# A change to a kernel

A Trainium2 kernel in raw Bass. Each change is traced through the code before it is run; then its result is given, and at the end why.

## The inputs

From the reference program:

~~~python
D_MODEL = 1024
BATCH = 1
SEQ = 512
DEPTH = 1
N_META = 16
EPS = 1e-6
POOL_WINDOWS = (2, 4, 8, 16)
N_POOL_GROUPS = 4
D_POOL = D_MODEL // 2
POOL_GROUP = D_POOL // N_POOL_GROUPS
N_HEADS = 8
D_LAT = D_MODEL // 8
N_IDX_HEADS = 8
D_IDX = 32
INDEX_SCALE = (N_IDX_HEADS ** -0.5) * (D_IDX ** -0.5)
ATTN_SCALE = D_LAT ** -0.5
Q_BLOCK = 128
TOP_K_MAX = 256
D_CONV = D_MODEL // 2
CONV_WIDTH = 3
N_BRANCH = 3
D_FF = -(-8 * D_MODEL // (3 * 256)) * 256
SPLITS = (D_POOL, N_HEADS * D_LAT, D_LAT, N_IDX_HEADS * D_IDX, D_IDX,
          N_IDX_HEADS, D_CONV, D_CONV, D_CONV, N_BRANCH * D_MODEL)
N_IN = sum(SPLITS)
PLE_DIM = 256
HEAD_DIM = 64
FOX_HEADS = 8
SB_HEADS = 8
FOX_WIDTH = FOX_HEADS * HEAD_DIM
SB_WIDTH = SB_HEADS * HEAD_DIM
D_FF_2 = 2816
FORGET_BIAS_INIT = 2.0
IN_SIZES = (FOX_WIDTH, FOX_WIDTH, FOX_WIDTH, FOX_HEADS, SB_WIDTH, SB_WIDTH, SB_WIDTH, D_MODEL, D_MODEL)
IN_WIDTH = 3 * FOX_WIDTH + FOX_HEADS + 3 * SB_WIDTH + 2 * D_MODEL
def setup_inputs(seed=0):
    out = dict(first_inputs(seed))
    for name, value in second_inputs(seed + 1).items():
        if name != "x":
            out[name + "_2"] = value
    return out
def setup_inputs(seed=0):
    import zlib
    import numpy as np
    out = dict(_drawn_inputs(seed))
    spreads = {}
    factors = {'b_gate': 8.0,
     'kv_norm_g': 3.856,
     'ffn1_norm_2': 2.801,
     'forget_bias_2': 45.992,
     'q_norm_2': 8.0,
     'k_norm_2': 8.0,
     'ffn2_norm_2': 3.363,
     'ple_norm_2': 54.576}
    for name, (base, spread) in spreads.items():
        noise = np.random.default_rng([zlib.crc32(name.encode()), seed]).standard_normal(out[name].shape)
        drawn = base * np.exp(spread * noise) if base else spread * noise
        out[name] = __import__('jax').numpy.asarray(drawn.astype(out[name].dtype))
    for name, factor in factors.items():
        out[name] = (out[name] * factor).astype(out[name].dtype)
    return out
~~~

## The kernel

This version passes the check below. Parts that the changes do not touch are left out, as marked.

~~~python
from contextlib import ExitStack
import concourse.bass as bass
from concourse import mybir
F32 = mybir.dt.float32
F32R = mybir.dt.float32r
ACT = mybir.ActivationFunctionType
ALU = mybir.AluOpType
AX = mybir.AxisListType
P = 128
D = 1024
DK = D // P
T = 512
# ... lines 13 to 16 left out
QB = T // P
# ... lines 18 to 20 left out
HEADS = 8
# ... lines 22 to 28 left out
HEAD_DIM = 64
DOWN_K = (8, 8, 6)
NEG = -1.0e30
UNITS = 4
# ... lines 33 to 64 left out
def col(t, n):
    return t[:, n:n + 1] if isinstance(n, int) else t[:, bass.ds(n, 1)]
def build(nc, I, out):
    with ExitStack() as ctx:
        def sb(name, shape, dt=F32):
            return ctx.enter_context(nc.sbuf_tensor(name, shape, dt))
        def sem(name):
            return ctx.enter_context(nc.semaphore(name))
        hT = sb("hT", [P, DK, TM])
        vec = sb("vec", [P, V_ROWS + DK])
        xh = sb("xh", [P, DK, ROW], F32R)
        xl = sb("xl", [P, DK, ROW], F32R)
        eps = sb("eps", [P, 1])
        m8 = sb("m8", [P, 8])
        raw = sb("raw", [P, 2, CH])
        whi = sb("whi", [P, 2, CH], F32R)
        wlo = sb("wlo", [P, 2, CH], F32R)
        rs = sb("rs", [P, TM])
        rt_start = (nc.sbuf_base + 31) // 32 * 32
        rt = sb("rt", [P, TM])
# ... lines 85 to 99 stand in the diff
        den = sb("den", [P, QB * HEADS])
        rden = sb("rden", [P, QB * HEADS])
        rtok = sb("rtok", [P, QB])
        fbias = sb("fbias", [8, 1])
        arena_cols = 27648
        lead = (128 - (nc.sbuf_base + 31) // 32 * 32) % 256 // 4
        if lead:
            sb("pad", [P, lead])
        start = (nc.sbuf_base + 31) // 32 * 32
        arena = sb("arena", [P, arena_cols])
        def at(name, off, shape, dt=F32):
            n = 1
            for s in shape[1:]:
                n *= s
            assert off + n <= arena_cols, name
            return nc.alloc_sbuf_tensor_at(name, shape, dt, offset=start + 4 * off)
        fh = at("fh", 0, [P, FK, T], F32R)
        fl = at("fl", FK * T, [P, FK, T], F32R)
        tmp = at("tmp", 2 * FK * T, [P, 4, T])
        ssh = at("ssh", 23552, [P, T], F32R)
# ... lines 120 to 124 left out
        cTl = nc.alloc_sbuf_tensor_at("cTl", [P, TM], F32R, offset=rt_start)
# ... lines 126 to 158 left out
        qF = at("qF", 0, [P, 4, T])
        kF = at("kF", 2048, [P, 4, T])
        qS = at("qS", 4096, [P, 4, T])
        kS = at("kS", 6144, [P, 4, T])
        yfh = at("yfh", 0, [P, 4, T], F32R)
        yfl = at("yfl", 2048, [P, 4, T], F32R)
        ysh = at("ysh", 4096, [P, 4, T], F32R)
        ysl = at("ysl", 6144, [P, 4, T], F32R)
        vF = at("vF", 8192, [P, QB, HEADS, P], F32R)
        qt1 = [at(f"qt1{z}", 12288 + 2048 * z, [P, T], F32R) for z in range(2)]
        qt2 = [at(f"qt2{z}", 12800 + 2048 * z, [P, T], F32R) for z in range(2)]
        kt1 = [at(f"kt1{z}", 13312 + 2048 * z, [P, T], F32R) for z in range(2)]
        kt2 = [at(f"kt2{z}", 13824 + 2048 * z, [P, T], F32R) for z in range(2)]
        vS = [at("vS0", 12288, [P, QB, 4, P], F32R), at("vS1", 16384, [P, QB, 4, P], F32R)]
        qs = at("qs", 18432, [P, 4, T])
        fpTh = at("fpTh", 18432, [P, QB, T], F32R)
        fpTl = at("fpTl", 20480, [P, QB, T], F32R)
        rtq = at("rtq", 22528, [P, 4, T])
        pu = at("pu", 22528, [P, UNITS, T])
# ... lines 178 to 190 stand in the diff
        m2h = at("m2h", 16384, [P, DK, T], F32R)
        m2l = at("m2l", 20480, [P, DK, T], F32R)
        sg = at("sg", 0, [P, DK, T])
        pTh = at("pTh", 4096, [P, 2, T], F32R)
        pTl = at("pTl", 5120, [P, 2, T], F32R)
        ptT = at("ptT", 7168, [P, 2, T])
        ps = ctx.enter_context(nc.psum_tensor("ps", [P, 8, 512], F32))
        raw_in = [sem("raw_in0"), sem("raw_in1")]
        raw_taken = sem("raw_taken")
        w_hi = sem("w_hi")
        w_lo = sem("w_lo")
        hi_part, lo_part = sem("hi_part"), sem("lo_part")
        tile_done = sem("tile_done")
        acc_free = sem("acc_free")
        consts, ones_done = sem("consts"), sem("ones_done")
        x_in = [sem(f"x_in{n}") for n in range(DK)]
        lat_in, lat_hi, lat_lo = [sem(f"lat_in{z}") for z in range(4)], sem("lat_hi"), sem("lat_lo")
        qi_in, qi_part_hi, qi_part_lo = sem("qi_in"), sem("qi_part_hi"), sem("qi_part_lo")
        vec_in, misc_in = sem("vec_in"), sem("misc_in")
        hq_ln = sem("hq_ln")
        sq_done, ssum_done, xh_done, x_split = sem("sq_done"), sem("ssum_done"), sem("xh_done"), sem("x_split")
        ss_done, rt_done, rs_done = sem("ss_done"), sem("rt_done"), sem("rs_done")
        dve_seq = sem("dve_seq")
        act_seq = sem("act_seq")
        ks_hi, ks_lo, qi_hi, qst_hi, qst_lo, wi_turned, wi_done = (
            sem("ks_hi"), sem("ks_lo"), sem("qi_hi"), sem("qst_hi"), sem("qst_lo"), sem("wi_turned"), sem("wi_done"))
        sc_zero = sem("sc_zero")
        edge_in = sem("edge_in")
        stk_zero, kw_in, stk_hi, stk_lo, kw_low = sem("stk_zero"), sem("kw_in"), sem("stk_hi"), sem("stk_lo"), sem("kw_low")
        ct_hi, ct_split, q_hi, q_split = sem("ct_hi"), sem("ct_split"), sem("q_hi"), sem("q_split")
        sum_split = sem("sum_split")
        hq_hi, hq_lo = sem("hq_hi"), sem("hq_lo")
        ks_dup, qst_dup = sem("ks_dup"), sem("qst_dup")
        s_ready, relu_done, score_acc = sem("s_ready"), sem("relu_done"), sem("score_acc")
        csq_done, css_done, crt_done, c_done, c_turned, ctok_done = (
            sem("csq_done"), sem("css_done"), sem("crt_done"), sem("c_done"), sem("c_turned"), sem("ctok_done"))
        pooled_done, mix_done, ah_done, a_split = sem("pooled_done"), sem("mix_done"), sem("ah_done"), sem("a_split")
        co_done, coh_done, co_split = sem("co_done"), sem("coh_done"), sem("co_split")
        sig_done, mul_done, m_done, mh_done, m_split = (
            sem("sig_done"), sem("mul_done"), sem("m_done"), sem("mh_done"), sem("m_split"))
        silu_done, h_done, h_hi, h_split = sem("silu_done"), sem("h_done"), sem("h_hi"), sem("h_split")
        xn_done, gain_done = sem("xn_done"), sem("gain_done")
        sq2_done, ssum2_done, ms2_done, rt2_done = sem("sq2_done"), sem("ssum2_done"), sem("ms2_done"), sem("rt2_done")
        units = ("lg_ready", "mx_done", "exp_done", "p_ready", "pt_ready", "pt_copy_a", "pt_copy_d", "pv_ready", "hi_done", "y_split")
        stacks = ("st_hi", "st_lo", "st_dup0", "st_dup1")
        att = {k: {n: sem(f"{k}_{n}") for n in names} for k, names in (
            ("dsa", units), ("fox", units + stacks + ("o_half", "y_sum")), ("sb", stacks))}
        hq_done, hq_ss, hq_rt, hq_out = sem("hq_done"), sem("hq_ss"), sem("hq_rt"), sem("hq_out")
        rtok_turned, rtok_done = sem("rtok_turned"), sem("rtok_done")
        fz_done, ft_done, f_done, f_hi, f_rows, f_lo = (
            sem("fz_done"), sem("ft_done"), sem("f_done"), sem("f_hi"), sem("f_rows"), sem("f_lo"))
# ... lines 242 to 289 left out
        def _(sp):
# ... lines 291 to 380 left out
            F, B = att["fox"], att["sb"]
# ... lines 382 to 384 left out
            sp.wait_ge(consts, 16)
# ... lines 386 to 389 left out
            for j in range(11):
                for third in range(6):
                    for n in STEPS[6 * j + third]:
# ... lines 393 to 395 left out
                        elif h is not None:
                            doubled(B, h - HEADS, sk1)
# ... lines 398 to 407 left out
                    square(C_O2 + j, wo2, i * (2 * CW) + CW * j, 2, i)
            ffn(2, I["ffn2_w_gate_2"][0].rearrange(kin, p=P), I["ffn2_w_up_2"][0].rearrange(kin, p=P),
                I["ffn2_w_down_2"][0].rearrange(kin, p=P))
            wg = I["w_ple_gate_2"][0].rearrange(kin, p=P)
            for j in range(4):
                square(C_PG + j, wg, CW * j)
                if j == 1:
                    sp.wait_ge(tile_done, 2 * C_PG)
                    sp.dma_start(ptT[:], I["p"].rearrange("(k p) t -> p k t", p=P)).then_inc(p_in, 16)
            wp = I["w_ple_proj_2"][0].rearrange(kin, p=P)
            s = slot(C_PP, 2, D)
            load(C_PP, [(s[:, 0:1], wp[:, 0:1]), (s[:, 1:2], wp[:, 1:2])])
            for n in range(DK - 1):
                sp.wait_ge(o_done, n + 1)
                sp.dma_start(out[P * n:P * n + P, :], hT[:, n, META:TM]).then_inc(o_out, 16)
            for z in range(2):
                sp.wait_ge(o_done, DK + z)
                sp.dma_start(out[P * (DK - 1):P * DK, CW * z:CW * z + CW],
                             hT[:, DK - 1, META + CW * z:META + CW * z + CW]).then_inc(o_out, 16)
# ... lines 427 to 441 stand in the diff
            def low(c, per=0, i=None):
                n = n_cols(c) // 4
                pool.wait_ge(w_hi, lin(c + 1, per, i))
                for part in range(4):
                    cs = slice(n * part, n * part + n)
                    ins = pool.tensor_tensor(wlo[:, c % 2, cs], raw[:, c % 2, cs], whi[:, c % 2, cs].bitcast(F32), ALU.subtract)
                ins.then_inc(w_lo, 1)
            def run(c0, c1, body):
                with pool.Fori(0, (c1 - c0) // body) as i:
                    for j in range(body):
                        low(c0 + j, body, i)
            piece = 2 * P
            pool.wait_ge(consts, 9)
            for z in range(4):
                if z < 3:
                    pool.wait_ge(lat_hi, z + 1)
                else:
                    pool.wait_ge(w_hi, C_LAT + 1)
                cs = slice(piece * z, piece * z + piece)
                pool.tensor_tensor(wlo[:, 0, cs], raw[:, 0, cs], whi[:, 0, cs].bitcast(F32),
# ... lines 462 to 474 left out
            pool.memset(sel[:], 0.0).then_inc(consts, 1)
            for z in range(2):
                pool.wait_ge(consts, 10 + z)
                pool.memset(kt2[z][far(z), :].bitcast(F32), 0.0).then_inc(consts, 1)
            for z, first in enumerate((0, 32, 64, 96)):
                pool.wait_ge(consts, 12 + z)
                pool.affine_select(out=sel[:], in_=sel[:], compare_op=ALU.not_equal, fill=1.0, base=-first,
                                   pattern=[[-1, HEADS], [0, P]], channel_multiplier=1).then_inc(consts, 1)
# ... lines 483 to 499 left out
            def low_of_part(c, part):
# ... lines 501 to 506 left out
                for z in range(2):
                    cs = slice(CW * k0 + half * z, CW * k0 + half * z + half)
                    ins = pool.tensor_tensor(wlo[:, c % 2, cs], raw[:, c % 2, cs], whi[:, c % 2, cs].bitcast(F32), ALU.subtract)
# ... lines 510 to 515 left out
            for z in range(2):
                pool.memset(sk2[z][far(z), :].bitcast(F32), 0.0).then_inc(st_zero, 1)
# ... lines 518 to 525 left out
            B = att["sb"]
            for j in range(14):
                c = C_SQ + j + 1
                for third in range(6):
                    for n in STEPS[6 * j + third]:
# ... lines 531 to 535 left out
                        elif h is not None:
                            stack_low(B, h - HEADS, qS, kS, sq1, sk1, sk2, *lowered(c, third))
# ... lines 538 to 546 left out
        def _(pe):
# ... lines 548 to 565 left out
            def chunk(c, hi, lo, per=0, i=None, X=None, full=(False, False), widths=(P, P), between=None, steps=None, ready=None):
# ... lines 567 to 569 left out
                for t in range(2):
                    if C_GB < c < C_WB or C_SQ <= c < C_MX:
                        pe.wait_ge(acc_free, 2 * (c - 1) + t + 1)
                    elif c >= 2:
# ... lines 574 to 661 left out
            def latent_sums():
                pe.wait_ge(consts, 9)
# ... lines 664 to 667 left out
                for q in range(QB):
                    mm = pe.transpose(ps[:, 1, HEADS * q:HEADS * q + HEADS], kw[D_IDX:KW, META + P * q:META + P * q + P],
                                      ident[D_IDX:KW, D_IDX:KW])
# ... lines 671 to 691 left out
            def turn_latents():
                pe.wait_ge(score_acc, len(SCORES))
                pe.wait_ge(c_done, 1)
                for q in range(QB):
                    pe.transpose(ps[:, 5, P * q:P * q + P], cT[:, P * q:P * q + P], ident[:])
                pe.transpose(ps[0:META, 7, 0:P], cT[:, T:TM], ident[:]).then_inc(c_turned, 1)
# ... lines 698 to 719 left out
            def attention(A, read, scores, key_tiles, value_piece, bank_left, extra=0):
# ... lines 721 to 724 left out
                def step(n):
# ... lines 726 to 738 left out
                    if n < QB * HEADS:
                        pe.wait_ge(A["p_ready"], n + 1)
# ... lines 741 to 757 left out
            def dsa_turn(n, q):
                src = pr[:, n % 2]
                for j in range(q + 1):
                    pe.transpose(ps[:, 5, P * j:P * j + P], src[:, P * j:P * j + P], ident[:])
                return pe.transpose(ps[0:META, 6, 0:P], src[:, P * (q + 1):P * (q + 1) + META], ident[:])
# ... lines 763 to 805 left out
            for q in range(QB):
                mm = pe.transpose(ps[:, 1, P * q:P * q + P], rs[:, META + P * q:META + P * q + P], ident[:])
# ... lines 808 to 846 left out
            F = att["fox"]
            B = att["sb"]
            def fox_scores(n):
                h, q = divmod(n, QB)
                w, z = P * (q + 1), h % 2
                b = 2 * (n % 2) + 1
                if q == 0:
                    pe.wait_ge(F["st_hi"], 2 * h + 2)
                    pe.wait_ge(F[f"st_dup{z}"], 48 * (h // 2) + 48)
                    pe.wait_ge(F["st_lo"], 2 * h + 2)
                pe.matmul(ps[:, b, 0:w], qt1[z][:, P * q:P * q + P], kt1[z][:, 0:w], start=True, stop=False, skip_group_check=True)
                pe.matmul(ps[:, b, 0:w], qt2[z][:, P * q:P * q + P], kt2[z][:, 0:w], start=False, stop=False, skip_group_check=True)
                return pe.matmul(ps[:, b, P * q:w], identr[:], causalr[:], start=False, stop=True, skip_group_check=True)
            def sb_scores(n):
                h, q = n // QB - HEADS, n % QB
                w, z = P * (q + 1), h % 2
                b = 2 * (n % 2) + 1
                if q == 0:
                    pe.wait_ge(st_zero, 2)
                    pe.wait_ge(B["st_hi"], 2 * h + 2)
# ... lines 867 to 876 stand in the diff
                o, v = ps[:, out_bank(h), P * j:T], values_of(h)
                if j == 0:
                    pe.wait_ge(F["pt_copy_a"], QB * (h + 1))
                    pe.wait_ge(F["pt_copy_d"], QB * (h + 1))
                    if h >= 2:
                        pe.wait_ge(F["y_sum"], h - 1)
                pe.matmul(o, v[:, j, :], fpTh[:, j, P * j:T], start=j == 0, stop=False)
                pe.matmul(o, v[:, j, :], fpTl[:, j, P * j:T], start=False, stop=j == QB - 1).then_inc(F["pv_ready"], 1)
            def second_step(n):
                h, q = divmod(n, QB)
                if n + 2 < SCORED:
                    scores(n + 2)
                if n < SCORED:
                    if n >= 2:
                        pe.wait_ge(F["pt_copy_a"], n - 1)
                        pe.wait_ge(F["pt_copy_d"], n - 1)
                    pe.wait_ge(F["p_ready"], n + 1)
                    for j in range(q + 1):
                        mm = pe.transpose(ps[:, turn_bank(n), P * j:P * j + P], pu[:, n % UNITS, P * j:P * j + P], ident[:])
                    mm.then_inc(F["pt_ready"], 1)
# ... lines 897 to 938 left out
        def _(act):
            act.dma_start(vec[:, 0:V_ROWS], I["vec"]).then_inc(vec_in, 16)
            act.preload_act_table_set("sqrt_and_others")
            def high(c, per=0, i=None):
# ... lines 943 to 946 left out
                act.activation(whi[:, c % 2, 0:n], raw[:, c % 2, 0:n], ACT.Copy).then_inc(w_hi, 1)
            def gained(n, gain, per=0, i=None, lo=META):
                nn = lin(n, per, i)
                act.activation(one(xh, nn)[:, lo:TM], one(hT, nn)[:, lo:TM], ACT.Copy,
                               scale=col(vec, lin(gain + n, per, i))).then_inc(xh_done, 1)
# ... lines 952 to 956 left out
            def feed(S, n, gain, per=0, i=None):
# ... lines 958 to 962 left out
                if S == 2:
                    act.activation(sq2, one(hT, lin(n, per, i))[:, META:TM], ACT.Square,
                                   scale=col(vec, lin(V_FIN + n, per, i))).then_inc(sq2_done, 1)
            def root(S):
                act.wait_ge(ss_done, S + 1)
                if S == 0:
                    act.activation(rt[:, 0:HALF], ps[:, 5, 0:HALF], ACT.Sqrt, bias=eps[:], scale=1.0 / D)
                    act.activation(rt[:, HALF:TM], ps[:, 7, 0:HALF], ACT.Sqrt, bias=eps[:], scale=1.0 / D).then_inc(rt_done, 1)
                else:
                    c = {1: C_F[0], 2: C_F[1], 3: C_FQ, 4: C_F[2], 5: C_PG}[S]
                    act.activation(rt[:, META:TM], ps[:, bank(c + 1, 0) + 1, :], ACT.Sqrt,
                                   bias=eps[:], scale=1.0 / D).then_inc(rt_done, 1)
            def ffn(f, S, gain):
                c = C_F[f]
                def up(c, n, per=0, i=None):
# ... lines 978 to 981 left out
                    act.activation(one(fh, lin(n, per, i)), tmp[:, 3, :], ACT.Copy).then_inc(h_hi, 1)
                root(S)
                if f == 1:
                    act.wait_ge(ms2_done, 1)
                    act.activation(rt[:, META:TM], ssum2, ACT.Sqrt, bias=eps[:], scale=1.0 / D).then_inc(rt2_done, 1)
# ... lines 987 to 1009 left out
            for n in range(DK):
                if n % 2 == 0:
                    z = n // 2
                    act.wait_ge(lat_in[z], 16)
                    act.activation(whi[:, 0, piece * z:piece * z + piece], raw[:, 0, piece * z:piece * z + piece],
                                   ACT.Copy).then_inc(lat_hi if z < 3 else w_hi, 1)
# ... lines 1016 to 1021 left out
            act.activation(stk[:, :, 0:KW], raw[:, 0, DK * P:DK * (P + KW)].rearrange("p (k n) -> p k n", k=DK),
                           ACT.Copy).then_inc(stk_hi, 1)
            for z in range(4):
                if z == 0:
                    act.wait_ge(qi_in, 16)
                elif z == 2:
                    act.wait_ge(raw_in[1], 32)
                cs = slice(CH // 4 * z, CH // 4 * z + CH // 4)
                act.activation(whi[:, 1, cs], raw[:, 1, cs], ACT.Copy).then_inc(qi_part_hi if z < 3 else w_hi, 1)
# ... lines 1031 to 1039 left out
            act.activation(kw[:].rearrange("p (z t) -> p z t", z=2), ps[64:64 + KW, b:b + 2, 0:HALF], ACT.Copy).then_inc(kw_low, 1)
            act.wait_ge(acc_free, 2 * C_LAT + 2)
            act.activation(sq[:], cl[:], ACT.Square).then_inc(csq_done, 1)
            act.activation(kst[0:D_IDX, :], kw[0:D_IDX, :], ACT.Copy).then_inc(ks_hi, 1)
            high(C_QI + 2)
            act.wait_ge(acc_free, 2 * C_QI + 2)
            act.activation(qih[:], qiT[:], ACT.Copy).then_inc(qi_hi, 1)
            for g in range(4):
                act.activation(qst[0:D_IDX, g:HEADS:4, :],
                               qiT[D_IDX * g:D_IDX * g + D_IDX, :, :], ACT.Copy).then_inc(qst_hi, 1)
            act.wait_ge(css_done, 1)
            act.wait_ge(rs_done, 1)
            act.activation(rt[:, 0:HALF], ps[:, 5, 0:HALF], ACT.Sqrt, bias=eps[:], scale=1.0 / D_LAT)
            act.activation(rt[:, HALF:TM], ps[:, 7, 0:HALF], ACT.Sqrt, bias=eps[:], scale=1.0 / D_LAT).then_inc(crt_done, 1)
            high(C_Q + 2)
            def high_quarter(c, z):
# ... lines 1056 to 1059 left out
                ins = act.activation(whi[:, c % 2, cs], raw[:, c % 2, cs], ACT.Copy)
# ... lines 1061 to 1071 left out
            act.activation(ctok[:, 0:QB, :].rearrange("p q d -> p (q d)"), ps[:, 5, :], ACT.Copy).then_inc(ctok_done, 1)
            act.activation(ctok[0:META, QB, :], ps[0:META, 7, 0:P], ACT.Copy).then_inc(ctok_done, 1)
# ... lines 1074 to 1078 left out
            for g in range(2):
                act.wait_ge(co_done, g + 1)
                act.activation(coh[:, g, :], co[:], ACT.Copy).then_inc(coh_done, 1)
            for g in range(4):
                act.wait_ge(mix_done, g + 1)
                act.activation(ah[:, g, :], ps[:, 2 * g + 1, :], ACT.Copy, scale=col(vec, V_PS + g)).then_inc(ah_done, 1)
            high(C_CB + 3)
            for g in range(2, 4):
                act.wait_ge(co_done, g + 1)
                act.activation(coh[:, g, :], co[:], ACT.Copy).then_inc(coh_done, 1)
            def gate(c, kind, q, bias, per, i):
                for t in range(2):
# ... lines 1091 to 1093 left out
                    act.activation(g, g, ACT.Sigmoid, **b).then_inc(sig_done, 1)
            act.wait_ge(c_done, 1)
            act.activation(cTh[:], cT[:], ACT.Copy).then_inc(ct_hi, 1)
# ... lines 1097 to 1105 left out
            def probabilities(A, n, src, dst):
                act.wait_ge(A["mx_done"], n + 1)
                act.activation(dst, src, ACT.Exp, bias=nmx[:, n:n + 1], scale=-1.0,
                               accum_out=den[:, n:n + 1]).then_inc(A["exp_done"], 1)
            def copy_turned(A, n, bank_no, turned, heads_kept):
# ... lines 1111 to 1116 left out
                act.activation(turned[:, 0:q + 1, P * q:P * q + P],
                               ps[:, bank_no, 0:P * (q + 1)].rearrange("p (j t) -> p j t", j=q + 1),
                               ACT.Copy).then_inc(A["pt_copy_a"], 1)
            A = att["dsa"]
            act.preload_act_table_set("exp_and_others")
            def query_high(h):
                act.activation(qh[:, h, P:T], qT[:, h, P:T], ACT.Copy).then_inc(q_hi, 1)
# ... lines 1124 to 1131 left out
            for slot in range(4 * 2 * DK):
                n = DSA_STEPS.get(slot)
                if n is not None:
                    if n % QB == QB - 1 and n >= QB:
                        h = n // QB - 1
                        act.wait_ge(A["pv_ready"], QB * (h + 1))
                        act.activation(ath[:, h, :], ps[:, 7, :], ACT.Copy).then_inc(A["hi_done"], 1)
# ... lines 1139 to 1146 left out
            def merged(hi, n, t, buf, m0, per, i):
                act.wait_ge(m_done, lin(m0 + n, per, i))
                act.activation(one(hi, lin(n - 1, per, i)), buf, ACT.Copy).then_inc(mh_done, 1)
            act.preload_act_table_set("sigmoid_and_others")
            act.wait_ge(acc_free, 2 * C_WB)
            with act.Fori(0, 2) as i:
                for q in range(2):
                    for t in range(2):
                        g = one(gb, lin(2 * q + t, 4, i))
                        act.activation(g, g, ACT.Sigmoid, bias=col(vec, lin(V_BG + DK + 2 * q + t, 4, i))).then_inc(sig_done, 1)
# ... lines 1157 to 1164 left out
            def high_parts(c):
                act.wait_ge(raw_in[c % 2], raw_level(c, 0, None))
                act.wait_ge(tile_done, 2 * (c - 1))
                for z in range(4):
                    cs = slice(CH // 4 * z, CH // 4 * z + CH // 4)
                    act.activation(whi[:, c % 2, cs], raw[:, c % 2, cs], ACT.Copy).then_inc(qi_part_hi if z < 3 else w_hi, 1)
            def head_root(n):
                act.wait_ge(hq_ss, n + 1)
                act.activation(rtq[:, n % 4, :], ps[:, 5 + 2 * (n % 2), :], ACT.Ln, bias=eps[:],
                               scale=1.0 / HEAD_DIM).then_inc(hq_ln, 1)
                act.wait_ge(hq_ln, n + 1)
                act.activation(rtq[:, n % 4, :], rtq[:, n % 4, :], ACT.Exp, scale=-0.5).then_inc(hq_rt, 1)
            def head_square(n, c):
# ... lines 1178 to 1184 left out
                act.activation(hqh[:, n % 2, :], rtq[:, n % 4, :], ACT.Copy).then_inc(hq_hi, 1)
# ... lines 1186 to 1202 left out
            act.activation(ft[:], ft[:], ACT.Exp, scale=-1.0).then_inc(act_seq, 1)
# ... lines 1204 to 1206 left out
            act.activation(fFs[:], fF[:], ACT.Copy).then_inc(f_hi, 1)
            act.wait_ge(consts, 16)
            for z in range(2):
                act.activation(kt2[z][far(z).start:far(z).start + HEADS, :], fF[:], ACT.Copy).then_inc(f_rows, 1)
            def values_high(c, t, v, j):
                act.wait_ge(tile_done, 2 * c + t + 1)
                for z in range(2):
                    q = 2 * t + z
                    ins = act.activation(v[:, q, j:j + 4, 0:HEAD_DIM],
                                         ps[:, bank(c, t), CW * z:CW * z + CW].rearrange("p (h d) -> p h d", h=4),
                                         ACT.Copy, scale=rtok[:, q:q + 1])
                ins.then_inc(v_hi, 1)
            def stack_high(A, h, q, k, q1, k1, read=None):
# ... lines 1220 to 1223 left out
                act.activation(q1[z][r, :], q[r, h // 2, :], ACT.Copy).then_inc(A["st_hi"], 1)
                act.activation(k1[z][r, :], k[r, h // 2, :], ACT.Copy).then_inc(A["st_hi"], 1)
# ... lines 1226 to 1228 left out
            stack_high(F, 1, qF, kF, qt1, kt1)
            act.wait_ge(rtok_done, 1)
            for j in range(2):
                for t in range(2):
                    values_high(C_FV + j, t, vF, 4 * j)
            def high_part(c, part):
                k0, k1 = part_rows(part)
                if part == 0:
                    act.wait_ge(raw_in[c % 2], raw_level(c, 0, None))
                    act.wait_ge(tile_done, 2 * (c - 1))
                act.activation(whi[:, c % 2, CW * k0:CW * k1], raw[:, c % 2, CW * k0:CW * k1],
                               ACT.Copy).then_inc(hi_part if part < 2 else w_hi, 1)
            def fox_unit(n):
                w = P * (n % QB + 1)
                if n >= UNITS:
                    act.wait_ge(F["pt_ready"], n - UNITS + 1)
                act.wait_ge(F["lg_ready"], n + 1)
                probabilities(F, n, ps[:, 2 * (n % 2) + 1, 0:w], pu[:, n % UNITS, 0:w])
            def stick_unit(n):
# ... lines 1248 to 1257 stand in the diff
            def second_step(n):
                h, q = divmod(n, QB)
                if n < SCORED:
                    copy_turned(F, n, turn_bank(n), fpTh, 1)
                if n + 2 < QB * HEADS:
                    fox_unit(n + 2)
                elif n + 2 < SCORED:
                    if n + 2 == QB * HEADS:
                        act.preload_act_table_set("sigmoid_and_others")
                    stick_unit(n + 2)
                if n % (2 * QB) == QB and n > QB:
                    pair_high(n // (2 * QB) - 1)
                if q == QB - 1 and h >= 1:
                    act.wait_ge(F["pv_ready"], QB * h)
                    if h >= 2:
                        act.wait_ge(F["y_sum"], h - 1)
                    act.activation(yhalf[0:HEAD_DIM, :], ps[HEAD_DIM:P, out_bank(h - 1), :], ACT.Copy).then_inc(F["o_half"], 1)
                s = stacked_at(n)
                if s is not None and s < HEADS:
                    stack_high(F, s, qF, kF, qt1, kt1, QB * (s - 1))
                elif s is not None:
# ... lines 1279 to 1281 left out
                    stack_high(B, s - HEADS, qS, kS, sq1, sk1, QB * (s - 1))
            fox_unit(0)
            fox_unit(1)
            B = att["sb"]
# ... lines 1286 to 1297 left out
            with act.Fori(0, 2) as i:
                for q in range(2):
                    for kind in range(2):
                        for t in range(2):
                            g = one(gates, lin(DK * kind + 2 * q + t, 4, i))
                            act.activation(g, g, ACT.Sigmoid).then_inc(sig_done, 1)
# ... lines 1304 to 1309 left out
            for j in range(4):
# ... lines 1311 to 1313 left out
                for t in range(2):
                    act.wait_ge(acc_free, 2 * c + t + 1)
                    act.activation(sg[:, 2 * j + t, :], sg[:, 2 * j + t, :], ACT.Sigmoid).then_inc(sig_done, 1)
                if j == 1:
                    for k in range(2):
                        act.wait_ge(p_in, 16)
                        act.activation(pTh[:, k, :], ptT[:, k, :], ACT.Copy).then_inc(ph_done, 1)
        @block.vector
        def _(dve):
            steps = [0]
            def link(ins):
                ins.then_inc(dve_seq, 1)
                steps[0] += 1
                dve.wait_ge(dve_seq, steps[0])
# ... lines 1328 to 1333 left out
            def split(X, n, gain, per=0, i=None, lo=META):
                nn = lin(n, per, i)
                dve.wait_ge(xh_done, lin(DK * X + n + 1, per, i))
                stt(one(xl, nn)[:, lo:TM], one(hT, nn)[:, lo:TM], col(vec, lin(gain + n, per, i)),
                    one(xh, nn)[:, lo:TM].bitcast(F32), ALU.mult, ALU.subtract).then_inc(x_split, 1)
# ... lines 1339 to 1354 left out
            def split_sums(S):
                r = ssum[:, META:TM]
                link(dve.tensor_copy(ssh[:], r))
                dve.tensor_tensor(ssl[:], r, ssh[:].bitcast(F32), ALU.subtract).then_inc(sum_split, 1)
            def closing_root():
                r = ssum[:, META:TM]
                dve.wait_ge(rt_done, 3)
                link(dve.reciprocal(r, rt[:, META:TM]))
                link(dve.tensor_tensor(ssum2, r, r, ALU.mult))
                dve.tensor_tensor(ssum2, ssum2, ps[:, bank(C_F[1] + 1, 1) + 1, :], ALU.mult).then_inc(ms2_done, 1)
                dve.wait_ge(rt2_done, 1)
                link(dve.reciprocal(rsx, rt[:, META:TM]))
                dve.tensor_tensor(rsx, rsx, r, ALU.mult).then_inc(rs_done, 1)
# ... lines 1368 to 1372 left out
            def scaled(o, c, t, per=0, i=None):
                done(c, t, per, i)
                dve.tensor_tensor(o, ps[0:o.shape[0], bank(c, t), :], rsx[0:o.shape[0]], ALU.mult).then_inc(acc_free, 1)
            def scaled_full(o, c, t):
                done(c, t)
                m, b = o.shape[0], bank(c, t)
                dve.tensor_tensor(o.rearrange("p (z t) -> p z t", z=2), ps[0:m, b:b + 2, 0:HALF], rs2[0:m],
                                  ALU.mult).then_inc(acc_free, 1)
            def update(n, b, factor, inc, per=0, i=None):
                x = one(hT, lin(n, per, i))[:, META:TM]
                stt(x, ps[:, b, :], factor, x, ALU.mult, ALU.add).then_inc(acc_free, inc)
            def ffn(f, S, factor, gain):
# ... lines 1385 to 1389 left out
                with dve.Fori(0, FK // 2) as i:
                    for j in range(2):
# ... lines 1392 to 1396 left out
                        dve.tensor_tensor(tmp[:, 3, :], tmp[:, 1, :], tmp[:, 2, :], ALU.mult).then_inc(h_done, 1)
# ... lines 1398 to 1402 left out
                if f == 1:
                    for n in range(DK):
                        x = hT[:, n, META:TM]
                        stt(x, x, vec[:, V_FIN + n:V_FIN + n + 1], ssum[:, META:TM], ALU.mult, ALU.mult).then_inc(xn_done, 1)
# ... lines 1407 to 1438 left out
            dve.tensor_tensor(vec[:, V_FP:V_FP + DK], vec[:, V_FIN:V_FIN + DK], vec[:, V_F1:V_F1 + DK], ALU.mult).then_inc(gain_done, 1)
# ... lines 1440 to 1460 left out
            link(dve.tensor_tensor(k2, ps[0:KW, b:b + 2, 0:HALF], k2, ALU.add))
            dve.tensor_tensor(kw[:], kw[:], rs[0:KW], ALU.mult).then_inc(acc_free, 1)
            dve.wait_ge(acc_free, 2 * C_LAT + 2)
            dve.wait_ge(ks_hi, 1)
            dve.tensor_tensor(kst[2 * D_IDX:3 * D_IDX, :], kw[0:D_IDX, :], kst[0:D_IDX, :].bitcast(F32), ALU.subtract).then_inc(ks_lo, 1)
            for t in range(2):
                scaled(qiT[:, t, :], C_QI, t)
            dve.wait_ge(acc_free, 2 * C_QI + 2)
            dve.wait_ge(qi_hi, 1)
            for g in range(4):
                r = slice(D_IDX * g, D_IDX * g + D_IDX)
                dve.tensor_tensor(qst[D_IDX:2 * D_IDX, g:HEADS:4, :], qiT[r, :, :], qih[r, :, :].bitcast(F32),
                                  ALU.subtract).then_inc(qst_lo, 1)
            def query(c, t):
                done(c, t)
                stt(qT[:, 2 * (c - C_Q) + t, :], ps[:, bank(c, t), :], ATTN_SCALE, rsx, ALU.mult, ALU.mult).then_inc(acc_free, 1)
            query(C_Q, 0)
            dve.wait_ge(wi_turned, 1)
            dve.tensor_scalar(wi[:].rearrange("p q h -> p (q h)"), ps[:, 1, 0:QB * HEADS], INDEX_SCALE, None,
                              ALU.mult).then_inc(wi_done, 1)
            dve.wait_ge(wi_done, 1)
            query(C_Q, 1)
# ... lines 1483 to 1489 stand in the diff
                r, a = ps[:, score_bank(n), 0:k1 - k0], sc[:, q, k0:k1]
                dve.wait_ge(relu_done, n + 1)
                if n:
                    dve.wait_ge(score_acc, n)
                stt(a, r, wi[:, q, h:h + 1], a, ALU.mult, ALU.add).then_inc(score_acc, 1)
            def search():
                for q in range(QB):
                    dve.wait_ge(score_acc, max(n for n in range(len(SCORES)) if SCORES[n][0] == q) + 1)
                    w = META + P * (q + 1)
                    s, diag = sc[:, q, 0:w], sc[:, q, w - P:w]
                    link(stt(diag, causal[:], -TAKEN / -NEG, diag, ALU.mult, ALU.add))
                    for _ in range(TOP_K // 8):
                        link(dve.max(m8[:], s))
                        link(dve.match_replace(s, m8[:], s, TAKEN))
                        yield
                    link(dve.tensor_scalar(s, s, TAKEN, NEG, ALU.not_equal, ALU.mult))
                    link(dve.tensor_tensor(diag, diag, causal[:], ALU.add))
                    yield
            steps_of_search = search()
# ... lines 1509 to 1517 left out
            link(dve.reciprocal(rc[:], rt[:]))
            stt(cT[:], cl[:], vec[:, V_KV:V_KV + 1], rc[:], ALU.mult, ALU.mult).then_inc(c_done, 1)
            def pool_group(g):
# ... lines 1521 to 1523 left out
                for d in range(g + 1):
                    sh, lo = 1 << d, (2 << d) - 1
                    nxt = win[:, d % 2, :]
                    link(dve.tensor_tensor(nxt[:, lo:TM], cur[:, lo:TM], cur[:, lo - sh:TM - sh], ALU.add))
                    cur = nxt
                stt(pooled[:, g, :], cur[:, META:TM], 1.0 / (2 << g), u[:, g, META:TM], ALU.mult, ALU.subtract).then_inc(pooled_done, 1)
# ... lines 1530 to 1541 left out
            for j in range(2):
                for t in range(2):
                    scaled_full(cv[t], C_CU + j, t)
                for t in range(2):
                    g = 2 * j + t
                    dve.wait_ge(acc_free, 2 * (C_CU + j) + t + 1)
                    link(dve.tensor_tensor(cv[t], cv[t], cc[:, g, :], ALU.mult))
                    link(dve.tensor_scalar(cy[:, g, :], cv[t][:, META - 2:TM - 2], vec[:, V_CW + g:V_CW + g + 1], None, ALU.mult))
                    for r in (1, 2):
                        w = V_CW + 4 * r + g
                        link(stt(cy[:, g, :], cv[t][:, META - 2 + r:TM - 2 + r], vec[:, w:w + 1], cy[:, g, :], ALU.mult, ALU.add))
                some_search(5 - 3 * j)
            def gated_conv(c):
                for t in range(2):
# ... lines 1556 to 1560 left out
                    dve.tensor_tensor(co[:], co[:], cy[:, g, :], ALU.mult).then_inc(co_done, 1)
# ... lines 1562 to 1565 left out
            for g in range(4):
                dve.wait_ge(ah_done, g + 1)
                stt(al[:, g, :], ps[:, 2 * g + 1, :], vec[:, V_PS + g:V_PS + g + 1], ah[:, g, :].bitcast(F32),
                    ALU.mult, ALU.subtract).then_inc(a_split, 1)
# ... lines 1570 to 1573 left out
            for i in range(2):
                for q in range(2):
# ... lines 1576 to 1580 left out
                    for t in range(2):
# ... lines 1582 to 1584 left out
                        dve.tensor_tensor(tmp[:, t, :], tmp[:, t, :], ps[:, b, :], ALU.mult).then_inc(mul_done, 1)
                        dve.tensor_tensor(tmp[:, 2 + t, :], tmp[:, 2 + t, :], ps[:, b + 1, :], ALU.mult).then_inc(acc_free, 1)
# ... lines 1587 to 1592 left out
            def normalise(A, n, probs):
                dve.wait_ge(A["exp_done"], n + 1)
                link(dve.reciprocal(rden[:, n:n + 1], den[:, n:n + 1]))
                dve.tensor_scalar(probs, probs, rden[:, n:n + 1], None, ALU.mult).then_inc(A["p_ready"], 1)
            A = att["dsa"]
            def dsa_unit(n):
# ... lines 1599 to 1605 left out
                if n >= 2:
                    dve.wait_ge(A["exp_done"], n - 1)
# ... lines 1608 to 1624 left out
            for j in range(1, QB):
                link(dve.memset(pT[:, j, seen_from(j):P * j], 0.0))
# ... lines 1627 to 1655 left out
            with dve.Fori(0, 2) as i:
                for n in range(4):
# ... lines 1658 to 1661 left out
                    dve.tensor_tensor(g, g, ps[:, bank(c, t), :], ALU.mult).then_inc(acc_free, 1)
# ... lines 1663 to 1674 left out
            def head_normed(n):
# ... lines 1676 to 1678 left out
                if n < 4:
                    link(dve.tensor_scalar(r, r, -(HEAD_DIM ** -0.5), None, ALU.mult))
                stt(dst[:, n % 4, :], qs[:, n % 4, :], vec[:, g:g + 1], r, ALU.mult, ALU.mult).then_inc(hq_out, 1)
# ... lines 1682 to 1697 left out
            dve.tensor_tensor(fz[:], ps[0:HEADS, bank(C_FL, 0), :], rsx[0:HEADS], ALU.mult).then_inc(acc_free, 2)
# ... lines 1699 to 1704 left out
            link(stt(fz[:], fz[:], 0.0, ft[:], ALU.min, ALU.subtract))
            dve.wait_ge(consts, 12)
            dve.tensor_tensor_scan(fF[:], fz[:], fz[:], 0.0, ALU.add, ALU.bypass).then_inc(f_done, 1)
# ... lines 1708 to 1713 left out
            def values_low(c, t, v, j, level):
                dve.wait_ge(v_hi, level)
                for z in range(2):
                    q = 2 * t + z
                    ins = stt(v[:, q, j:j + 4, HEAD_DIM:P], ps[:, bank(c, t), CW * z:CW * z + CW].rearrange("p (h d) -> p h d", h=4),
                              rtok[:, q:q + 1], v[:, q, j:j + 4, 0:HEAD_DIM].bitcast(F32), ALU.mult, ALU.subtract)
                ins.then_inc(acc_free, 1)
            for j in range(2):
                for t in range(2):
                    values_low(C_FV + j, t, vF, 4 * j, 2 * j + t + 1)
            F = att["fox"]
            def fox_least(n):
                w = P * (n % QB + 1)
                dve.wait_ge(F["lg_ready"], n + 1)
                dve.tensor_reduce(nmx[:, n:n + 1], ps[:, 2 * (n % 2) + 1, 0:w], AX.X, ALU.min).then_inc(F["mx_done"], 1)
            def fox_share(n):
                normalise(F, n, pu[:, n % UNITS, 0:P * (n % QB + 1)])
            def fox_low(n):
                q = n % QB
                hi, lo = (x[:, 0:q + 1, P * q:P * q + P] for x in (fpTh, fpTl))
                dve.wait_ge(F["pt_copy_a"], n + 1)
                dve.tensor_tensor(lo, ps[:, turn_bank(n), 0:P * (q + 1)].rearrange("p (j t) -> p j t", j=q + 1), hi.bitcast(F32),
                                  ALU.subtract).then_inc(F["pt_copy_d"], 1)
            def fox_sum(h):
                dve.wait_ge(F["o_half"], h + 1)
                if h % 2 == 0 and h:
                    dve.wait_ge(F["y_split"], h // 2)
# ... lines 1741 to 1749 stand in the diff
                    fox_least(n + 2)
                if n < SCORED:
                    fox_low(n)
                if n + 2 < QB * HEADS:
                    fox_share(n + 2)
                elif n + 2 < SCORED:
                    stick_share(n + 2)
                if n % QB == QB - 1 and n >= QB:
                    fox_sum(n // QB - 1)
            def sb_projection(c, t):
                if c < C_SK:
                    done(c, t)
                    stt(qS[:, 2 * (c - C_SQ) + t, :], ps[:, bank(c, t), :], HEAD_DIM ** -0.5, rsx,
                        ALU.mult, ALU.mult).then_inc(acc_free, 1)
                else:
                    scaled(kS[:, 2 * (c - C_SK) + t, :], c, t)
            for n in range(2):
                fox_least(n)
                fox_share(n)
# ... lines 1769 to 1779 left out
            with dve.Fori(0, 2) as i:
                for q in range(2):
                    c = C_MX + q
                    for t in range(2):
# ... lines 1784 to 1788 left out
                        dve.tensor_tensor(g, g, ps[:, b, :], ALU.mult).then_inc(mul_done, 1)
                        dve.tensor_tensor(g2, g2, ps[:, b + 1, :], ALU.mult).then_inc(acc_free, 1)
# ... lines 1791 to 1804 left out
            for n in range(DK):
                dve.wait_ge(tile_done, 2 * C_PP + n + 1)
                dve.wait_ge(sig_done, 40 + n + 1)
                for z, (b, cs) in enumerate(last_parts(n)):
# ... lines 1809 to 1811 left out
                    dve.tensor_tensor(g, g, ps[:, b, 0:cs.stop - cs.start], ALU.mult).then_inc(acc_free, 1)
# ... lines 1813 to 1843 left out
~~~

## The check

Each version is built for the chip and then run in the instruction-level simulator with its race detector on. The run must end, and the outputs must be finite and agree with the reference within bounds. A version can fail by a data race, a semaphore race, a deadlock, NaN or inf, wrong values, a read of memory that it has not written, or a refusal by the build. The simulator fills memory that was never written with NaN and refuses most reads of bytes that still belong to an earlier tile.

## Change 1, to the kernel above

~~~diff
--- before.py
+++ after.py
@@ -85,15 +85,14 @@
         sq = sb("sq", [P, TM])
         ssum_start = (nc.sbuf_base + 31) // 32 * 32
         ssum = sb("ssum", [P, TM])
-        ident = sb("ident", [P, P])
+        zone_start = (nc.sbuf_base + 31) // 32 * 32
+        zone = sb("zone", [P, 4 * P])
+        ident = nc.alloc_sbuf_tensor_at("ident", [P, P], F32, offset=zone_start + 4 * 3 * P)
         identr = sb("identr", [P, P], F32R)
         ones = sb("ones", [P, P], F32R)
         causalr = sb("causalr", [P, P], F32R)
-        strictr = sb("strictr", [P, P], F32R)
-        first_start = (nc.sbuf_base + 31) // 32 * 32
         onesblk = sb("onesblk", [P, P], F32R)
         causal = sb("causal", [P, P])
-        strict = sb("strict", [P, P])
         wi = sb("wi", [P, QB, HEADS])
         rest = sb("rest", [P, 3 * HEADS * QB])
         nmx = sb("nmx", [P, QB * HEADS])
@@ -178,13 +177,12 @@
         hqh = at("hqh", 20480, [P, 2, T], F32R)
         hql = at("hql", 21504, [P, 2, T], F32R)
         sel = at("sel", 24576, [P, HEADS, P])
-        rest_of = at("rest_of", 24576, [P, 2, T])
         fz = at("fz", 25600, [8, T])
         ft = at("ft", 26112, [8, T])
         fF = at("fF", 26624, [8, T])
         fFs = at("fFs", 27136, [8, T], F32R)
         sq1 = [at(f"sq1{z}", 25600 + 1536 * z, [P, T], F32R) for z in range(2)]
-        sk1 = [at("sk10", 26112, [P, T], F32R), nc.alloc_sbuf_tensor_at("sk11", [P, T], F32R, offset=first_start)]
+        sk1 = [at("sk10", 26112, [P, T], F32R), at("sk11", 15872, [P, T], F32R)]
         sk2 = [at("sk20", 26624, [P, T], F32R), nc.alloc_sbuf_tensor_at("sk21", [P, T], F32R, offset=ssum_start)]
         ysum, yhalf = rt[:, 0:T], sq[:, 0:T]
         gates = at("gates", 8192, [P, 2 * DK, T])
@@ -427,15 +425,15 @@
             sp.wait_ge(o_out, 16 * (DK + 1))
         @block.gpsimd
         def _(pool):
-            pool.memset(ident[:], 0.0).then_inc(consts, 1)
+            pool.memset(zone[:, 2 * P:4 * P], 0.0).then_inc(consts, 1)
             pool.memset(causal[:], 0.0).then_inc(consts, 1)
-            pool.memset(strict[:], 0.0).then_inc(consts, 1)
+            pool.memset(zone[:, P:2 * P], 0.0).then_inc(consts, 1)
             pool.memset(onesblk[:].bitcast(F32), 0.0).then_inc(consts, 1)
             pool.wait_ge(consts, 4)
             tri = dict(pattern=[[-1, P]], channel_multiplier=1)
             pool.affine_select(out=ident[:], in_=ident[:], compare_op=ALU.not_equal, fill=1.0, base=0, **tri).then_inc(consts, 1)
             pool.affine_select(out=causal[:], in_=causal[:], compare_op=ALU.is_ge, fill=NEG, base=0, **tri).then_inc(consts, 1)
-            pool.affine_select(out=strict[:], in_=strict[:], compare_op=ALU.is_ge, fill=NEG, base=-1, **tri).then_inc(consts, 1)
+            pool.memset(zone[:, 0:P], 0.0).then_inc(consts, 1)
             for z, o in enumerate((0, HEAD_DIM)):
                 pool.wait_ge(consts, 7 + z)
                 pool.memset(onesblk[o:o + HEAD_DIM, o:o + HEAD_DIM].bitcast(F32), 1.0).then_inc(consts, 1)
@@ -867,10 +865,11 @@
                     pe.wait_ge(B[f"st_dup{z}"], 16 * (h // 2) + 16)
                     pe.wait_ge(B["st_lo"], 2 * h + 2)
                 pe.matmul(ps[:, b, 0:w], sq1[z][:, P * q:P * q + P], sk1[z][:, 0:w], start=True, stop=False, skip_group_check=True)
-                pe.matmul(ps[:, b, 0:w], sq1[z][:, P * q:P * q + P], sk2[z][:, 0:w], start=False, stop=False, skip_group_check=True)
-                return pe.matmul(ps[:, b, P * q:w], identr[:], strictr[:], start=False, stop=True, skip_group_check=True)
+                return pe.matmul(ps[:, b, 0:w], sq1[z][:, P * q:P * q + P], sk2[z][:, 0:w], start=False, stop=True, skip_group_check=True)
             def scores(n):
-                if n >= 2:
+                if n >= QB * HEADS + 2:
+                    pe.wait_ge(F["p_ready"], n - 1)
+                elif n >= 2:
                     pe.wait_ge(F["exp_done"], n - 1)
                 (fox_scores if n < QB * HEADS else sb_scores)(n).then_inc(F["lg_ready"], 1)
             def value_piece(h, j):
@@ -1248,10 +1247,11 @@
                 w = P * (n % QB + 1)
                 z = ps[:, 2 * (n % 2) + 1, 0:w]
                 act.wait_ge(F["pt_ready"], n - UNITS + 1)
-                act.wait_ge(F["p_ready"], n - 1)
+                if n < QB * HEADS + UNITS:
+                    act.activation(pu[:, n % UNITS, w - 1:w], zone[:, 0:1], ACT.Copy)
                 act.wait_ge(F["lg_ready"], n + 1)
-                act.activation(pu[:, n % UNITS, 0:w], z, ACT.Sigmoid)
-                act.activation(rest_of[:, n % 2, 0:w], z, ACT.Sigmoid, scale=-1.0).then_inc(F["exp_done"], 1)
+                act.activation(pu[:, n % UNITS, 0:w - 1], z[:, 0:w - 1], ACT.Sigmoid)
+                act.activation(z, z, ACT.Sigmoid, scale=-1.0).then_inc(F["exp_done"], 1)
             def pair_high(i):
                 act.wait_ge(F["y_sum"], 2 * i + 2)
                 act.activation(outputs_of(i)[0], ysum, ACT.Copy).then_inc(F["hi_done"], 1)
@@ -1483,7 +1483,6 @@
             dve.wait_ge(consts, 9)
             dve.tensor_copy(identr[:], ident[:])
             dve.tensor_scalar(causalr[:], causal[:], -1.0, None, ALU.mult)
-            dve.tensor_copy(strictr[:], strict[:])
             dve.wait_ge(sc_zero, 1)
             def add_score(n):
                 q, h, k0, k1 = SCORES[n]
@@ -1741,9 +1740,9 @@
                 dve.tensor_tensor(ysum[near(h), :], ps[0:HEAD_DIM, out_bank(h), :], yhalf[0:HEAD_DIM, :], ALU.add).then_inc(F["y_sum"], 1)
             def stick_share(n):
                 w = P * (n % QB + 1)
-                p, rest = pu[:, n % UNITS, 0:w - 1], rest_of[:, n % 2, 0:w]
+                p, rest = pu[:, n % UNITS, 0:w - 1], ps[:, 2 * (n % 2) + 1, 0:w]
                 dve.wait_ge(F["exp_done"], n + 1)
-                link(dve.tensor_tensor_scan(rest[:, ::-1], rest[:, ::-1], rest[:, ::-1], 1.0, ALU.mult, ALU.bypass))
+                link(dve.tensor_tensor_scan(rest[:, ::-1], rest[:, ::-1], zone[:, 4 * P - w:4 * P][:, ::-1], 0.0, ALU.mult, ALU.max))
                 dve.tensor_tensor(p, p, rest[:, 1:w], ALU.mult).then_inc(F["p_ready"], 1)
             def second_step(n):
                 if n + 2 < QB * HEADS:
~~~

### Trace

1. The hunks, in order.
   - Allocation: `ident` moves into columns 384..511 of a new `zone` [P, 512]. `strictr`, `strict` and `first_start` go.
   - Arena: `rest_of` goes. `sk1[1]` moves to arena offset 15872.
   - Pool: memsets of `zone[:, 256:512]`, `zone[:, 128:256]` and `zone[:, 0:128]` replace those of `ident` and `strict` and the strict select.
   - PE: the mask matmul is dropped, the second product gets `stop=True`, and `scores(n)` waits `p_ready` from n = 34.
   - Activation: the `p_ready` wait is removed, one column of `pu` is zeroed for early units, and the second sigmoid is in place in PSUM bank 1 or 3.
   - Vector: the `strictr` copy goes. The scan runs in PSUM with `zone` as second input, initial 0.0, ops mult and max.

2. Allocation and space. Added: 2048 bytes for `zone`. Removed: 3 × 512. Net growth is 512 bytes, a multiple of 256, so `lead` is unchanged. The largest parts are the arena at 110592, hT, xh and xl near 16896 each if ROW is near 528, raw/whi/wlo near 16384 each if CH is 2048, and four rows of 2112: 218880. `zone` adds 2048, the five P×P tensors add 2560, and small tensors about 1.5 KB, giving near 225000 against 229376. ROW, CH and V_ROWS are in lines left out, so this stays an estimate with roughly 4 KB left.

3. Initialisation. Is every byte of `zone` written before use? The first memset covers 256..511, the third 128..255, and the seventh increment's memset 0..127. The `ident` select follows `pool.wait_ge(consts, 4)`, so its bytes are zero by then. The count stays 4 + 3 = 7, so `wait_ge(consts, 7 + z)` for onesblk still holds, then 9, 10 and so on up to 16. The late memset of columns 0..127 touches no byte of `ident`. Vector waits `consts` 12 and Activation waits 16 before their first zone accesses, both above 7, and later Pool increments are chained behind `consts` 7. Closed.

4. Mask arithmetic. For q = 0, w = 128 and the second input is `zone[:, 384:512]`, the identity. Row r scans from column 127 down: state is max(0·rest, 0) = 0 until column r, where it becomes max(0, 1) = 1, then column r−1 gives rest[r−1], and so on. `p[j] *= rest[j+1]`: for j = r−1 the factor is 1, for j < r−1 it is the product over j+1..r−1, and for j ≥ r it is 0. That is the strict mask. For q = 2, w = 384 reads zone 128..511, zeros then identity. For q = 3, w = 512 reads 0..511. Sigmoids are nonnegative, so max with 0 leaves products alone. Unmasked logits beyond the diagonal are finite and `sk1`/`sk2` are read for the same columns as before. Values agree.

5. The last column of `pu`. The transposes read 0:w while the sigmoid now writes 0:w−1. Units 32..35 satisfy `n < QB * HEADS + UNITS` and zero column w−1 of slots 0..3. QB = UNITS = 4, so unit 36 has slot 0 and w = 128 again, and unit 63 has slot 3 and w = 512; the zero column stays. Vector writes only 0:w−1. The zeroing follows `pt_ready` n−3, which means the transposes of unit n−4 have read the slot. It precedes `exp_done` on the same FIFO engine, then `p_ready`, then PE. Closed.

6. Operand legality. The scan has one PSUM input and one SBUF input, and `tensor_tensor` takes p from SBUF and rest from PSUM. The Trainium skill's PSUM page limits a Vector instruction to one PSUM tensor input; both comply. The writes are fp32. Both views start at partition 0. The scan's result is linked before the product reads it.

7. Same-engine order on Activation. The first sigmoid reads z and the second overwrites z. The ScalarE queue is strict FIFO by the skill, and this is a write after a read with no result passed between them. The in-place form reads and writes the same elements. The zero column and the sigmoid output are disjoint.

8. Does PE overwrite a bank still held by Vector? Unit 32 uses bank 1. Its next writer is `scores(34)`, which waits `p_ready` ≥ 33, meaning `stick_share(32)` has finished. `scores(35)` waits 34 for bank 3, and `scores(63)` waits 62 for unit 61. `scores(32)` and `scores(33)` follow fox units 30 and 31, whose banks are last read by the Exp, covered by `exp_done` 31 and 32. After unit 63, PE waits `p_ready` 64 for its transposes, so later PE writes are ordered. Turn and output banks cannot be 1 or 3, since scores two ahead already occupy them before each transpose. No bank conflict.

9. Does the new wait close a cycle? In step n, `scores(n+2)` needs `stick_share(n)`, which Vector issues in step n−2. It needs `exp_done` n+1 from `stick_unit(n)` in Activation's step n−2, which needs `lg_ready` n+1 from PE's step n−2 and `pt_ready` n−3. For n = 32 all of these come from PE steps ≤ 30. PE then waits the same `p_ready` n+1 anyway for its transposes. No cycle.

10. The dropped Activation wait `p_ready` ≥ n−1 protected `rest_of`. The bank now takes that role, and `lg_ready` n+1 implies PE saw `p_ready` n−1 from n = 34. Closed.

11. `sk11` at 15872..16383 is exactly `kt2[1]` (13824 + 2048). Its first write is for head s = 9, with `read` = 4·8 = 32, the level of units 0..31, which includes head 7, the last reader of `kt2[1]`. The body of that wait is left out. The doubling DMA needs the high copies first. `vS0` ends at 14336 and `vS1` starts at 16384, so neither overlaps.

12. `gates` spans 8192..16383, and its row 15 is 15872..16383. Could it be written while `sk11` is still read by `scores(61..63)`? Fourteen chunks from C_SQ (2+2+2+8) are interleaved with the steps. In row order, row 15 comes from the last tile, done after third 83. Stacking ends by j = 10, so the scores of head 15 come soon after third 66. PE issues those first, and matmuls complete in order before the tile's `tile_done`. The gate write lines and STEPS are left out, so this rests on row order.

13. Weighing. The riskiest new access is Vector's in-place scan in banks 1 and 3, closed by `pe.wait_ge(F["p_ready"], n - 1)`. The remaining doubt is `sk11` against `gates` row 15 and the space estimate. No printed line shows a fault, so a pass is the forecast.

Verdict before the run: it passes the check (chance of passing: 80 in 100).

### Result

The version read memory that it had not written, or went out of bounds.

~~~text
RuntimeError: Attempt to read data for sbuf tensor ident_49 (id: 20) accessed memory that's potentially conflicting with
  - zone (line 70, 
~~~

## Trying a fix

The message refuses a read made through `ident_49` because its bytes conflict with `zone`; it is cut after "(line 70,". Change 1 allocates `ident` as a second tensor at `zone_start + 4 * 3 * P`, which is columns 384..511 of `zone`. Pool zeroes columns 256..511 through `zone`, waits for `consts` 4, then the first select reads `in_=ident[:]`. The bytes are written and ordered, but their last writer is the other tensor. The same slip runs backwards later: the select writes through `ident`, and `stick_share` reads those columns through `zone[:, 4 * P - w:4 * P]`. Zeroing through `ident` would cure only the first direction. A repair that keeps the bytes shared has to give both uses one tensor, so `ident` becomes a view of `zone`.

~~~diff
--- before.py
+++ after.py
@@ -86,7 +86,6 @@
         ssum_start = (nc.sbuf_base + 31) // 32 * 32
         ssum = sb("ssum", [P, TM])
-        zone_start = (nc.sbuf_base + 31) // 32 * 32
         zone = sb("zone", [P, 4 * P])
-        ident = nc.alloc_sbuf_tensor_at("ident", [P, P], F32, offset=zone_start + 4 * 3 * P)
+        ident = zone[:, 3 * P:4 * P]
         identr = sb("identr", [P, P], F32R)
         ones = sb("ones", [P, P], F32R)
~~~

Every memset, select, transpose and scan now names `zone`, so no read crosses to another tensor. Addresses, semaphore counts and the space total stay as they were. Slicing a view again has precedent in `rsx[0:HEADS]` and `ysum[near(h), :]`; a left-out use of `ident` that needs a tensor handle is a small risk. The run stopped early, so the in-place PSUM scan and `sk11` against row 15 of `gates` remain untested; the trace's ordering argument supports both. Chance of passing: 83 in 100.

The patched version failed with a data race.

~~~text
RaceCondition: Single-core race (core 0)
WRITE(ps) without proper synchronization with prior op READ(ps) which is Activation instruction #628, but this WRITE is only synchronized with Activation instructions through #620.
Prior Instruction I-10060 : ACT Activation wait:S[fox_lg_ready]>=33 out=[dt.float32@pu_115_set:[[2048, 128], [1, 127]]] in=[dt.float32@ps_set+512:[[4096, 128], [1, 127]], 0, 1, 0] func=ActivationFunctionType.Sigmoid 
Current Instruction I-10061 : ACT Activation out=[dt.float32@ps_set+512:[[4096, 128], [1, 128]]] in=[dt.float32@ps_set+512:[[4096, 128], [1, 128]], 0, -1, 0] func=ActivationFunctionType.Sigmoid  update:S[fox_exp_done]++1
~~~

### A second try, on top of the first

The run shows the first fault gone: nothing names `ident` or `zone`, and another fault that it hid now shows, a data race in `stick_unit`. I-10060 is the sigmoid of unit 32 (`fox_lg_ready` at least 33) reading 127 columns at `ps` offset 512; I-10061 is the second sigmoid, writing 128 columns there. The read is Activation instruction #628, while the write is ordered only after #620. Change 1 set this off by turning the output `rest_of` into `z`. Step 7 of the trace took queue order as enough; the detector asks for completion. `exp_done` comes only on the second sigmoid, so nothing signals the first. The repair here is a count on the read and a wait before the write. A semaphore of its own avoids `act_seq`, whose other uses are partly left out.

~~~diff
--- before.py
+++ after.py
@@ -213,4 +213,5 @@
             sem("ks_hi"), sem("ks_lo"), sem("qi_hi"), sem("qst_hi"), sem("qst_lo"), sem("wi_turned"), sem("wi_done"))
         sc_zero = sem("sc_zero")
+        stick_read = sem("stick_read")
         edge_in = sem("edge_in")
         stk_zero, kw_in, stk_hi, stk_lo, kw_low = sem("stk_zero"), sem("kw_in"), sem("stk_hi"), sem("stk_lo"), sem("kw_low")
@@ -1250,5 +1251,6 @@
                     act.activation(pu[:, n % UNITS, w - 1:w], zone[:, 0:1], ACT.Copy)
                 act.wait_ge(F["lg_ready"], n + 1)
-                act.activation(pu[:, n % UNITS, 0:w - 1], z[:, 0:w - 1], ACT.Sigmoid)
+                act.activation(pu[:, n % UNITS, 0:w - 1], z[:, 0:w - 1], ACT.Sigmoid).then_inc(stick_read, 1)
+                act.wait_ge(stick_read, n - QB * HEADS + 1)
                 act.activation(z, z, ACT.Sigmoid, scale=-1.0).then_inc(F["exp_done"], 1)
             def pair_high(i):
~~~

Unit 32 raises `stick_read` to 1 and waits for 1; each later stick unit adds one, so unit 63 waits for 32. Only Activation counts and waits, so no cycle across engines arises. One more semaphore must fit the 256 on the core, of which some are reserved; the printed list leaves room for it. Vector's scan and product are linked, and `p_ready` guards the bank against PE. What is left is `sk11` against row 15 of `gates`, which rests on left-out lines. Chance of passing: 82 in 100.

The patched version passed the check.

The run confirms both repairs together: `ident` as a view of `zone`, and `stick_read` between the two sigmoids (not run on a chip). The patch cures the faults for the check. It keeps the in-place scan and gives up only that Activation could start the second sigmoid before the first ended. The try's room for one more semaphore rests partly on left-out lines, since `p_in` and `v_hi` are not in the printed list; the build accepted it.

## Why change 1 failed

Two rules decide the case. The first is in the check's own terms: the simulator refuses most reads of bytes that still belong to another tensor, whatever they hold. Before the change, `pool.memset(ident[:], 0.0)` wrote under the name that the select read.

The second comes from the race report. On Activation, a write over bytes that an earlier compute instruction of the same engine reads must be ordered after the completion of that read, by an explicit drain or by a wait, for example on a count that the reading instruction, or a compute instruction queued after it on that engine, raises; place in the queue alone does not count as that order. Before the change the second sigmoid wrote `rest_of`, which the first did not touch, so the pair needed nothing between them.

The aliasing fault is the checker's objection only. The bytes hold zeros, and the memset is ordered before the select by the wait on `consts`. The slice keeps the intended bytes, so for the chip it changes nothing here. The wait on `stick_read` does change the order, but it too answers only the detector: the two sigmoids run in order on one engine, the second passes over the same elements in the same order, and it takes no result of the first.

On a chip. Only the checker objects to this; by the code and the pages no harm to the result on a chip follows (not run).

The trace in hindsight. Step 3 went wrong. It asked whether every byte of `zone` was written and closed with "The `ident` select follows `pool.wait_ge(consts, 4)`, so its bytes are zero by then". That is true of the bytes, but it assumed that a write through `zone` counts for a read through `ident`. The `alloc_sbuf_tensor_at` line next to the memset and `in_=ident[:]` showed the crossing before any run. The step also says that Vector waits for `consts` 12 before its first access to `zone`, but `dve.tensor_copy(identr[:], ident[:])` reads columns 384..511 after a wait for 9; that is still above 7, so the order holds. Step 13 repeated the miss with "No printed line shows a fault".

Step 2 measured against 229376 bytes, while the Trainium skill's SBUF page gives about 208 KiB usable after the descriptor scratch. Its estimate near 225000 exceeds that figure. The patched version keeps a `zone` of the same size, which settles that the build accepts it.

Step 7 closed the in-place sigmoid on strict FIFO. That gives queue order, and the check asks for completion of the first sigmoid before the second writes. The run of the first try refused exactly this pair. The printed lines already showed it: the first sigmoid had no `then_inc` and nothing stood between it and the second, so no wait ahead of the second could cover its read of `z`.

To carry over. When a change lays a second `alloc_sbuf_tensor_at` name over part of a tensor, check for each read, in both directions, that the bytes were last written under the name that the read uses, even if the bytes themselves are initialised and ordered. When it turns an output into an in-place one, check that the write is ordered after the completion of every earlier read of those bytes, on the same engine too, through an explicit drain or a wait, for example on a semaphore raised by the read or by a later compute instruction of its engine.
